# Ordering around the normalised MoE input: the ScalarE inverse-RMS and scaled copy of the residual, and the TensorE entry to the expert loops

A Trainium2 kernel in raw Bass, reviewed for correctness before it was run.

## The reference

~~~python
import math
import jax, jax.numpy as jnp
from jax import lax
import numpy as np
D_MODEL = 2048
BATCH = 1
SEQ = 256
DEPTH = 1
CHUNK = 64
HEAD_DIM = 128
SWA_Q_HEADS = 8
SWA_KV_HEADS = 2
WINDOW = 128
WINDOW_CHUNKS = WINDOW // CHUNK
SB_HEADS = 8
SB_BLOCK = 128
DN_HEADS = 8
DN_CONV = 4
SWA_Q_W = SWA_Q_HEADS * HEAD_DIM
SWA_KV_W = SWA_KV_HEADS * HEAD_DIM
SB_W = SB_HEADS * HEAD_DIM
DN_W = DN_HEADS * HEAD_DIM
IN_WIDTHS = (SWA_Q_W, SWA_KV_W, SWA_KV_W,
             SB_W, SB_W, SB_W,
             3 * DN_W, DN_HEADS, DN_HEADS, DN_W,
             D_MODEL, D_MODEL, D_MODEL)
N_IN = sum(IN_WIDTHS)
N_GROUPS = 4
EXPERTS_PER_GROUP = 8
N_EXPERTS = N_GROUPS * EXPERTS_PER_GROUP
TOP_K = 2
D_EXPERT = 512
MOE_BLOCK = 128
PLE_DIM = 256
kernel_name = "hybrid_swa_stickbreak_gdn_hiermoe"
def rms_norm(x, gain, eps=1e-6):
    xf = x.astype(jnp.float32)
    y = xf * lax.rsqrt(jnp.mean(xf * xf, axis=-1, keepdims=True) + eps)
    return (y * gain.astype(jnp.float32)).astype(x.dtype)
def l2_norm(x, eps=1e-6):
    return x * lax.rsqrt(jnp.sum(x * x, axis=-1, keepdims=True) + eps)
def sliding_window_sink_attention(q, k, v, q_gain, k_gain, sinks):
    B, S, Hq, d = q.shape
    Hkv = k.shape[2]
    G = Hq // Hkv
    nC = S // CHUNK
    q = rms_norm(q, q_gain).astype(jnp.float32)
    k = rms_norm(k, k_gain).astype(jnp.float32)
    v = v.astype(jnp.float32)
    qc = q.reshape(B, nC, CHUNK, Hkv, G, d)
    kc = k.reshape(B, nC, CHUNK, Hkv, d)
    vc = v.reshape(B, nC, CHUNK, Hkv, d)
    def band(t):
        parts = [jnp.pad(t, ((0, 0), (j, 0), (0, 0), (0, 0), (0, 0)))[:, :nC]
                 for j in range(WINDOW_CHUNKS - 1, -1, -1)]
        return jnp.concatenate(parts, axis=2)
    kb, vb = band(kc), band(vc)
    offs = jnp.repeat(jnp.arange(WINDOW_CHUNKS - 1, -1, -1), CHUNK)
    valid = (jnp.arange(nC)[:, None] - offs[None, :]) >= 0
    scores = jnp.einsum('bcqhgd,bckhd->bchgqk', qc, kb) * (d ** -0.5)
    scores = jnp.where(valid[None, :, None, None, None, :], scores, -jnp.inf)
    sink = sinks.astype(jnp.float32).reshape(Hkv, G)[None, None, :, :, None, None]
    m = jnp.maximum(jnp.max(scores, axis=-1, keepdims=True), sink)
    e = jnp.exp(scores - m)
    probs = e / (jnp.sum(e, axis=-1, keepdims=True) + jnp.exp(sink - m))
    out = jnp.einsum('bchgqk,bckhd->bcqhgd', probs, vb)
    return out.reshape(B, S, Hq * d)
def stick_breaking_attention(q, k, v, q_gain, k_gain):
    B, S, H, d = q.shape
    q = rms_norm(q, q_gain).astype(jnp.float32) * (d ** -0.5)
    k = rms_norm(k, k_gain).astype(jnp.float32)
    v = v.astype(jnp.float32)
    outs = []
    for start in range(0, S, SB_BLOCK):
        end = start + SB_BLOCK
        z = jnp.einsum('bqhd,bkhd->bhqk', q[:, start:end], k[:, :end])
        causal = jnp.arange(end)[None, :] < (start + jnp.arange(SB_BLOCK))[:, None]
        log_not = jnp.where(causal, jax.nn.log_sigmoid(-z), 0.0)
        between = lax.cumsum(log_not, axis=3, reverse=True) - log_not
        a = jnp.where(causal, jnp.exp(jax.nn.log_sigmoid(z) + between), 0.0)
        outs.append(jnp.einsum('bhqk,bkhd->bqhd', a, v[:, :end]))
    return jnp.concatenate(outs, axis=1).reshape(B, S, H * d)
def causal_depthwise_conv(x, w):
    K = w.shape[0]
    S = x.shape[1]
    xp = jnp.pad(x, ((0, 0), (K - 1, 0), (0, 0)))
    y = xp[:, 0:S] * w[0]
    for j in range(1, K):
        y = y + xp[:, j:j + S] * w[j]
    return y
def gated_delta_net(q, k, v, a, b, z, a_log, dt_bias, out_gain):
    B, S, H, d = q.shape
    nC = S // CHUNK
    f32 = jnp.float32
    q = l2_norm(q.astype(f32)) * (d ** -0.5)
    k = l2_norm(k.astype(f32))
    v = v.astype(f32)
    beta = jax.nn.sigmoid(b.astype(f32))
    g = -jnp.exp(a_log.astype(f32)) * jax.nn.softplus(a.astype(f32) + dt_bias.astype(f32))
    def chunks(t):
        return t.reshape(B, nC, CHUNK, H, -1).transpose(0, 3, 1, 2, 4)
    qc, kc, vc = chunks(q), chunks(k), chunks(v)
    bc = chunks(beta[..., None])[..., 0]
    gc = lax.cumsum(chunks(g[..., None])[..., 0], axis=3)
    idx = jnp.arange(CHUNK)
    lower_incl = idx[:, None] >= idx[None, :]
    strict = idx[:, None] > idx[None, :]
    decay = jnp.exp(jnp.where(lower_incl, gc[..., :, None] - gc[..., None, :], -jnp.inf))
    kbeta = kc * bc[..., None]
    n_mat = -jnp.where(strict, jnp.einsum('bhncd,bhnkd->bhnck', kbeta, kc) * decay, 0.0)
    t_mat = jnp.eye(CHUNK, dtype=f32) + n_mat
    power = n_mat
    for _ in range(int(math.log2(CHUNK)) - 1):
        power = power @ power
        t_mat = t_mat + t_mat @ power
    u = t_mat @ (vc * bc[..., None])
    w = t_mat @ (kbeta * jnp.exp(gc)[..., None])
    attn_qk = jnp.where(lower_incl, jnp.einsum('bhncd,bhnkd->bhnck', qc, kc) * decay, 0.0)
    g_last = gc[..., -1]
    def step(state, xs):
        q_i, k_i, u_i, w_i, a_i, g_i, gl_i = xs
        v_new = u_i - w_i @ state
        o = (q_i * jnp.exp(g_i)[..., None]) @ state + a_i @ v_new
        state = (state * jnp.exp(gl_i)[..., None, None]
                 + jnp.einsum('bhck,bhcv->bhkv', k_i * jnp.exp(gl_i[..., None] - g_i)[..., None], v_new))
        return state, o
    xs = tuple(jnp.moveaxis(t, 2, 0) for t in (qc, kc, u, w, attn_qk, gc, g_last))
    state0 = jnp.zeros((B, H, d, d), f32)
    _, o = lax.scan(step, state0, xs)
    o = o.transpose(1, 0, 3, 2, 4).reshape(B, S, H, d)
    o = rms_norm(o, out_gain) * jax.nn.silu(z.astype(f32).reshape(B, S, H, d))
    return o.reshape(B, S, H * d)
def hierarchical_moe(h, w_group, b_group, w_router, b_router, w_gate, w_up, w_down):
    B, S, D = h.shape
    N = B * S
    hf = h.reshape(N, D)
    group_logits = (hf @ w_group).astype(jnp.float32) + b_group.astype(jnp.float32)
    group_probs = jax.nn.softmax(group_logits, axis=-1)
    group_idx = jnp.argmax(group_logits, axis=-1)
    group_p = jnp.take_along_axis(group_probs, group_idx[:, None], axis=1)[:, 0]
    exp_logits = ((hf @ w_router).astype(jnp.float32) + b_router.astype(jnp.float32)).reshape(
        N, N_GROUPS, EXPERTS_PER_GROUP)
    in_group = jnp.take_along_axis(exp_logits, group_idx[:, None, None], axis=1)[:, 0]
    top_vals, top_idx = lax.top_k(in_group, TOP_K)
    weights = jax.nn.softmax(top_vals, axis=-1) * group_p[:, None]
    expert_id = group_idx[:, None] * EXPERTS_PER_GROUP + top_idx
    M = N * TOP_K
    flat_e = expert_id.reshape(M)
    order = jnp.argsort(flat_e)
    sorted_e = flat_e[order]
    sorted_tok = order // TOP_K
    counts = jnp.bincount(flat_e, length=N_EXPERTS)
    padded = (counts + MOE_BLOCK - 1) // MOE_BLOCK * MOE_BLOCK
    pad_end = jnp.cumsum(padded)
    pad_start = pad_end - padded
    start = jnp.cumsum(counts) - counts
    dest = pad_start[sorted_e] + jnp.arange(M) - start[sorted_e]
    n_blocks = (M + N_EXPERTS * (MOE_BLOCK - 1) + MOE_BLOCK - 1) // MOE_BLOCK
    P = n_blocks * MOE_BLOCK
    buf_tok = jnp.zeros((P,), jnp.int32).at[dest].set(sorted_tok.astype(jnp.int32))
    x_buf = hf[buf_tok].reshape(n_blocks, MOE_BLOCK, D)
    block_e = jnp.minimum(jnp.searchsorted(pad_end, jnp.arange(n_blocks) * MOE_BLOCK, side='right'),
                          N_EXPERTS - 1)
    def expert_block(args):
        xb, e = args
        hid = jax.nn.silu(xb @ w_gate[e]) * (xb @ w_up[e])
        return hid @ w_down[e]
    y_buf = lax.map(expert_block, (x_buf, block_e)).reshape(P, D)
    y_sorted = y_buf[dest]
    w_sorted = weights.reshape(M)[order].astype(y_sorted.dtype)
    y = jax.ops.segment_sum(y_sorted * w_sorted[:, None], sorted_tok, num_segments=N)
    return y.reshape(B, S, D)
def setup_inputs(seed: int = 0) -> dict:
    key = jax.random.key(seed)
    ks = jax.random.split(key, 32)
    f32 = jnp.float32
    def normal(i, shape, fan_in):
        return jax.random.normal(ks[i], shape, f32) * (fan_in ** -0.5)
    def gain(i, shape):
        return 1.0 + 0.02 * jax.random.normal(ks[i], shape, f32)
    L = DEPTH
    return {
        "x": jax.random.normal(ks[0], (BATCH, SEQ, D_MODEL), f32),
        "p": jax.random.normal(ks[1], (DEPTH, BATCH, SEQ, PLE_DIM), f32),
        "mix_norm": gain(2, (L, D_MODEL)),
        "w_in": normal(3, (L, D_MODEL, N_IN), D_MODEL),
        "swa_q_norm": gain(4, (L, HEAD_DIM)),
        "swa_k_norm": gain(5, (L, HEAD_DIM)),
        "swa_sinks": 0.5 * jax.random.normal(ks[6], (L, SWA_Q_HEADS), f32),
        "sb_q_norm": gain(7, (L, HEAD_DIM)),
        "sb_k_norm": gain(8, (L, HEAD_DIM)),
        "dn_conv": normal(9, (L, DN_CONV, 3 * DN_W), DN_CONV),
        "dn_a_log": jnp.log(jax.random.uniform(ks[10], (L, DN_HEADS), f32, 1.0, 8.0)),
        "dn_dt_bias": 0.1 * jax.random.normal(ks[11], (L, DN_HEADS), f32),
        "dn_out_norm": gain(12, (L, HEAD_DIM)),
        "w_branch_a": normal(13, (L, SWA_Q_W, D_MODEL), SWA_Q_W),
        "w_branch_b": normal(14, (L, SB_W, D_MODEL), SB_W),
        "w_branch_c": normal(15, (L, DN_W, D_MODEL), DN_W),
        "w_out": normal(16, (L, D_MODEL, D_MODEL), D_MODEL),
        "ffn_norm": gain(17, (L, D_MODEL)),
        "w_group": normal(18, (L, D_MODEL, N_GROUPS), D_MODEL),
        "b_group": 0.01 * jax.random.normal(ks[19], (L, N_GROUPS), f32),
        "w_router": normal(20, (L, D_MODEL, N_EXPERTS), D_MODEL),
        "b_router": 0.01 * jax.random.normal(ks[21], (L, N_EXPERTS), f32),
        "w_e_gate": normal(22, (L, N_EXPERTS, D_MODEL, D_EXPERT), D_MODEL),
        "w_e_up": normal(23, (L, N_EXPERTS, D_MODEL, D_EXPERT), D_MODEL),
        "w_e_down": normal(24, (L, N_EXPERTS, D_EXPERT, D_MODEL), D_EXPERT),
        "ple_norm": gain(25, (L, D_MODEL)),
        "w_ple_gate": normal(26, (L, D_MODEL, D_MODEL), D_MODEL),
        "w_ple_proj": normal(27, (L, PLE_DIM, D_MODEL), PLE_DIM),
    }
def reference(x, p, mix_norm, w_in, swa_q_norm, swa_k_norm, swa_sinks, sb_q_norm, sb_k_norm,
              dn_conv, dn_a_log, dn_dt_bias, dn_out_norm, w_branch_a, w_branch_b, w_branch_c,
              w_out, ffn_norm, w_group, b_group, w_router, b_router, w_e_gate, w_e_up, w_e_down,
              ple_norm, w_ple_gate, w_ple_proj):
    B, S, _ = x.shape
    split_at = [int(c) for c in np.cumsum(IN_WIDTHS)[:-1]]
    for i in range(DEPTH):
        xn = rms_norm(x, mix_norm[i])
        proj = xn @ w_in[i]
        (aq, ak, av, bq, bk, bv, c_qkv, c_a, c_b, c_z, g_a, g_b, g_c) = jnp.split(proj, split_at, axis=-1)
        out_a = sliding_window_sink_attention(
            aq.reshape(B, S, SWA_Q_HEADS, HEAD_DIM), ak.reshape(B, S, SWA_KV_HEADS, HEAD_DIM),
            av.reshape(B, S, SWA_KV_HEADS, HEAD_DIM), swa_q_norm[i], swa_k_norm[i], swa_sinks[i])
        out_b = stick_breaking_attention(
            bq.reshape(B, S, SB_HEADS, HEAD_DIM), bk.reshape(B, S, SB_HEADS, HEAD_DIM),
            bv.reshape(B, S, SB_HEADS, HEAD_DIM), sb_q_norm[i], sb_k_norm[i])
        c_qkv = jax.nn.silu(causal_depthwise_conv(c_qkv, dn_conv[i]))
        cq, ck, cv = jnp.split(c_qkv, 3, axis=-1)
        out_c = gated_delta_net(
            cq.reshape(B, S, DN_HEADS, HEAD_DIM), ck.reshape(B, S, DN_HEADS, HEAD_DIM),
            cv.reshape(B, S, DN_HEADS, HEAD_DIM), c_a, c_b, c_z, dn_a_log[i], dn_dt_bias[i], dn_out_norm[i])
        merged = (jax.nn.sigmoid(g_a) * (out_a.astype(xn.dtype) @ w_branch_a[i])
                  + jax.nn.sigmoid(g_b) * (out_b.astype(xn.dtype) @ w_branch_b[i])
                  + jax.nn.sigmoid(g_c) * (out_c.astype(xn.dtype) @ w_branch_c[i]))
        x = x + merged @ w_out[i]
        x = x + hierarchical_moe(rms_norm(x, ffn_norm[i]), w_group[i], b_group[i], w_router[i],
                                 b_router[i], w_e_gate[i], w_e_up[i], w_e_down[i])
        ple_gate = jax.nn.sigmoid(rms_norm(x, ple_norm[i]) @ w_ple_gate[i])
        x = x + ple_gate * (p[i] @ w_ple_proj[i])
    return x
_drawn_inputs = setup_inputs
def setup_inputs(seed=0):
    import zlib
    import numpy as np
    out = dict(_drawn_inputs(seed))
    spreads = {}
    factors = {'swa_q_norm': 6.576,
     'swa_k_norm': 5.509,
     'swa_sinks': 8.0,
     'sb_q_norm': 19.036,
     'sb_k_norm': 10.722,
     'dn_dt_bias': 3.016,
     'dn_out_norm': 4.706,
     'b_group': 5.133,
     'b_router': 16.931,
     'ple_norm': 58.367,
     'ffn_norm': 2.801}
    for name, (base, spread) in spreads.items():
        noise = np.random.default_rng([zlib.crc32(name.encode()), seed]).standard_normal(out[name].shape)
        drawn = base * np.exp(spread * noise) if base else spread * noise
        out[name] = __import__('jax').numpy.asarray(drawn.astype(out[name].dtype))
    for name, factor in factors.items():
        out[name] = (out[name] * factor).astype(out[name].dtype)
    return out
~~~

## The kernel before

This version failed with a data race:

~~~text
RaceCondition: Single-core race (core 0)
READ(rs2) without proper synchronization with prior op WRITE(rs2) which is Activation instruction #618, but this READ is only synchronized with Activation instructions through #617.
Prior Instruction I-7403 : ACT Activation out=[dt.float32@rs2_set+4:[[8, 128], [1, 2]]] in=[dt.float32@rs2_set+4:[[8, 128], [1, 2]], 0, -0.5, 0] func=ActivationFunctionType.Exp  update:S[act_step]++1
Current Instruction I-7404 : ACT Activation out=[dt.float32@hp_set:[[4096, 128], [1, 2048]]] in=[dt.float32@x_tok_set:[[4096, 128], [1, 16], [16, 128]], 0, dt.float32@rs2_set+4:[[8, 128], [1, 1]], 0] func=ActivationFunctionType.Copy  update:S[h_tok]++1
~~~

Parts that the change does not touch are left out, as marked.

~~~python
import concourse.bass as bass
from concourse import mybir
from contextlib import ExitStack
F32 = mybir.dt.float32
F32R = mybir.dt.float32r
I32 = mybir.dt.int32
ALU = mybir.AluOpType
ACT = mybir.ActivationFunctionType
AX = mybir.AxisListType
ds = bass.ds
P = 128
D = 2048
KT = D // P
S = 256
TT = S // P
CH = 64
NCH = S // CH
NH = 8
SWQ, SWK, SWV = 0, 1024, 1280
SBQ, SBK, SBV = 1536, 2560, 3584
DNQ, DNK, DNV, DNAB, DNZ = 4608, 5632, 6656, 7680, 7696
GATE = 8720
N_IN = GATE + 3 * D
NE, NG, EPG = 32, 4, 8
DE = 512
WIN = 32
NSLOT = 2 * S
PLE = 256
HS = P ** -0.5
EPS = 1e-6
BIG = 1e30
F_NGC, F_BETA, F_BEG, F_KD, F_SINK, F_EGL, F_CONV = 0, 2, 4, 6, 8, 9, 13
NF = 25
SMALL = 20
EXP_LN_SET = 6
PAIRS, PRO = 4, 4
NG_U, NU = 72, 88
# ... lines 38 to 43 left out
TRANSPOSE_AT = (26, 44, 62, 73)
PL_PIECE = (0, 1, 3, 4)
CHUNK_BANK = (0, 1, 2, 3, 4, 5, 0, 1)
ACC_BANK = (6, 4, 2, 0)
CHUNK_ORDER = (0, 1, 4, 5, 2, 3, 6, 7)
def hybrid_trunk(nc, x, p, mix_norm, w_in, swa_q_norm, swa_k_norm, swa_sinks, sb_q_norm, sb_k_norm, dn_conv,
# ... lines 50 to 52 left out
    with ctx:
        def sb(name, shape, dt=F32):
            return ctx.enter_context(nc.sbuf_tensor(name, shape, dt))
# ... lines 56 to 68 left out
        def sem(name):
            name = base.get(name, (name, 0))[0]
            if name not in sems:
                sems[name] = ctx.enter_context(nc.semaphore(name))
# ... lines 73 to 150 left out
        pple = mo[:, 0:4096].rearrange("p (t n) -> p t n", t=TT)
        h_tok = hp[:, :].rearrange("p (t k c) -> p t k c", t=TT, k=KT)
        h_rows = hp[:, :].rearrange("p (t n) -> p t n", t=TT)
        x_n = hp[:, :].rearrange("p (t n) -> p t n", t=TT)
# ... lines 155 to 177 left out
        NPL = 8
# ... lines 179 to 182 left out
        bank = [ctx.enter_context(nc.psum_tensor(f"bank{i}", [P, 512], F32)) for i in range(8)]
# ... lines 184 to 296 left out
        def _(pool):
# ... lines 298 to 304 left out
            pool.memset(masksw[:], 0.0)
            pool.drain()
            pool.tensor_copy(iota[:], ioi).then_inc(sem("iota"), 1)
            sel_(out=ident[:], in_=ident[:], compare_op=ALU.not_equal, fill=1.0, base=0, pattern=[[-1, P]],
# ... lines 309 to 317 left out
            sel_(out=sufc, in_=ones[:], compare_op=ALU.is_gt, fill=0.0, base=0, pattern=[[-1, P]], channel_multiplier=1)
            pool.drain()
            pool.memset(capdn[0:CH, CH:P], -BIG)
            pool.memset(nmask[0:CH, CH:P], 0.0)
            pool.memset(cumc[0:CH, CH:P], 0.0)
            pool.drain()
            pool.memset(sufc[CH:P, 0:CH], 0.0)
            pool.memset(masksw[CH:P, 1, CH:P], -BIG)
            pool.drain()
            pool.memset(masksw[0:CH, 0, CH:P], -BIG)
            pool.memset(masksw[0:CH, 2, CH:P], -BIG)
            pool.drain()
            pool.memset(masksw[:, 1, 0:CH], -BIG)
            pool.tensor_scalar(desc[:, 0:NG], iota[:, 0:NG], -1.0, float(NG), ALU.mult, ALU.add)
            pool.tensor_scalar(desc[:, NG:NG + NE], iota[:, 0:NE], -1.0, float(NE), ALU.mult, ALU.add)
            pool.tensor_scalar(thr[:], iota[0:NE, 0:8], float(WIN), float(WIN), ALU.mult, ALU.add)
            pool.drain().then_inc(sem("consts"), 1)
            def lo(p, t):
                pool.wait_ge(*event("w_hi", t + 1))
# ... lines 337 to 345 left out
            pool.tensor_copy(abh[:], abw)
            pool.drain()
            pool.tensor_tensor(abl[:], abw, abh[:], ALU.subtract).then_inc(sem("ab_parts"), 1)
        @block.tensor
        def _(pe):
# ... lines 351 to 615 left out
                    pe.wait_ge(*event("x1", 2 * n - 2))
                for j in range(4):
                    if n == 0:
                        pe.wait_ge(*event("mT_lo", 2 * j + 2))
                    unit(out_units(n)[j], bank[2 * (n % 2):2 * (n % 2) + 2], lambda k, t: mh[:, k, tok(t)],
                         lambda k, t: ml[:, k, tok(t)], 4 * j, j == 0, j == 3)
                    if n == 0 and j == 0:
                        merged_transposes(3)
                    if n and j == 1:
                        x1_transposes(n - 1)
                    if n and j == 2:
                        part_logits(n - 1)
            x1_transposes(3)
            pe.wait_ge(*event("lT", 1))
            for t in range(TT):
                pe.wait_ge(*event("x1T", 7 + t))
                logits = bank[7][:, t * 36:t * 36 + 36]
                mm(logits, lT[:, t * P:t * P + P], ident[0:NG + NE, 0:NG + NE], start=True, stop=False)
                for k in range(4):
                    m = mm(logits, x1T[1][:, k, t * P:t * P + P], wr[:, 12 + k, :], start=False, stop=(k == 3))
            m.then_inc(sem("logits"), 1)
            pe.wait_ge(*event("p_in", 32))
            for j in range(2):
                for t in range(TT):
                    m = pe.transpose(bank[0][:, (2 * j + t) * P:(2 * j + t) * P + P], pin[:, t, j * P:j * P + P], ident[:])
            m.then_inc(sem("pT_mm"), 1)
            pe.wait_ge(*event("chosen", 1))
            O = rt[:, 6]
            mm(bank[7][:, 0:32], upper[:], O[:, 0, :], start=True, stop=False, skip_group_check=True)
            mm(bank[7][:, 32:64], upper[:], O[:, 1, :], start=False, stop=False, skip_group_check=True)
            mm(bank[7][:, 32:64], ones[:], O[:, 0, :], start=False, stop=False, skip_group_check=True)
            mm(bank[6][0:NE, 128:256], O[:, 0, :], ones[:], start=True, stop=False)
            mm(bank[6][0:NE, 128:256], O[:, 1, :], ones[:], start=False, stop=True).then_inc(sem("counts"), 1)
            pe.wait_ge(*event("windows", 1))
            for t in range(TT):
                mm(bank[7][:, t * 32:t * 32 + 32], cntb, upper[0:NE, 0:NE], start=False, stop=(t == 1),
                   skip_group_check=True)
            mm(bank[2][:, 0:32], cntb, upper[0:NE, 0:NE], start=True, stop=True)
            mm(bank[2][:, 32:64], nwb, upper[0:NE, 0:NE], start=True, stop=True)
            mm(bank[2][:, 64:96], nwb, ident[0:NE, 0:NE], start=True, stop=True).then_inc(sem("slots"), 1)
            def combine(v, t):
                if t == 0:
                    pe.wait_ge(*event("y", v))
                pe.wait_ge(*event("x2", 2 * v - 1 + t))
                for j in range(4):
                    m = mm(bank[4 + j][:], swT[32 * j:32 * j + 32, t, :], ysb[32 * j:32 * j + 32, :], start=True, stop=True)
                return m
            def window(v, gate_full, full, odd, last):
                pe.wait_ge(*event("selw", v))
                pe.wait_ge(*event("hidden", v))
                for t in range(TT):
                    for j in range(4):
                        m = mm(bank[0][32 * j:32 * j + 32, :], selw[:, t, :], h_rows[:, t, 512 * j:512 * j + 512],
                               start=(t == 0), stop=(t == 1))
                m.then_inc(sem("xg_mm"), 1)
                combine(v, 0).then_inc(sem("c_mm"), 1)
                pe.wait_ge(*event("xg", v))
                for q in range(4):
                    m = pe.transpose(bank[1][:, q * P:q * P + P], xg[:, q * P:q * P + P], ident[:])
                m.then_inc(sem("xw_mm"), 1)
                pe.wait_ge(*event("xw", v))
                for i, b in ((0, 0), (1, 0), (2, 1), (3, 1)):
                    piece, n = (i + 6 * odd, gate_full) if i < 2 else (i, full)
                    pe.wait_ge(*event(f"mfull{piece}", n))
                    for k in range(8):
                        for j in range(4):
                            m = mm(bank[b][32 * j:32 * j + 32, 0:P], xw[:, 8 * (i % 2) + k, :],
                                   m_gu[piece][:, k, j * P:j * P + P], start=(i % 2 == 0 and k == 0),
                                   stop=(i % 2 == 1 and k == 7))
                            if last and i == 2 and k == 0 and j == 0:
                                m.then_inc(sem("mused1"), 1)
                    if i == 1:
                        m.then_inc(sem("gate_mm"), 1)
                        combine(v, 1).then_inc(sem("c_mm"), 1)
                    elif i == 3:
                        m.then_inc(sem("up_mm"), 1)
                    elif last:
                        m.then_inc(sem(f"mused{i}"), 1)
                pe.wait_ge(*event("sw", v))
                for t in range(TT):
                    m = pe.transpose(bank[2][:, t * P:t * P + P], sw[:, t, :], ident[:])
                    if last and t == 0:
                        m.then_inc(sem("mused3"), 1)
                m.then_inc(sem("swT_mm"), 1)
                pe.wait_ge(*event("swT", v))
                pe.wait_ge(*event("hidden", v + 1))
                pe.transpose(bank[2][:, S:S + P], hh, ident[:]).then_inc(sem("hT_mm"), 1)
                pe.wait_ge(*event("hidT", v))
                for i in range(2):
                    pe.wait_ge(*event(f"mfull{4 + i}", full))
                    for a in range(2):
                        for j in range(4):
                            c = 2 * i + a
                            m = mm(bank[3][32 * j:32 * j + 32, :], hT[:, 32 * c:32 * c + 32],
                                   m_down[i][:, 0, a, j * 512:j * 512 + 512], start=(c == 0), stop=(c == 3))
                    if i == 1:
                        m.then_inc(sem("y_mm"), 1)
                    elif last:
                        m.then_inc(sem("mused4"), 1)
            def expert(h, odd):
                e = 2 * h + odd
                gate_full, full = (h + 1) * 16, (e + 1) * 16
                more = pe.value_load(jobs[0:1, 0, ds(e, 1)], min_val=0, max_val=7)
                w0 = pe.value_load(jobs[0:1, 1, ds(e, 1)], min_val=0, max_val=64)
                with pe.If(more > 0):
                    with pe.Fori(0, more) as w:
                        window(w0 + w + 1, gate_full, full, odd, False)
                window(w0 + more + 1, gate_full, full, odd, True)
            def ple_part(n):
                for t in range(TT):
                    for j in range(2):
                        m = mm(bank[t][:], kT_sw[:, j, t * P:t * P + P], wpp[:, j, ds(n * 512, 512)],
                               start=(j == 0), stop=(j == 1))
                m.then_inc(sem("pple_mm"), 1)
            pe.wait_ge(*event("jobs", 1))
            pe.wait_ge(*event("pT", 1))
            pe.wait_ge(*event("wpp_in", 16))
            with pe.Fori(0, 2) as h:
                for odd in range(2):
                    expert(h, odd)
                    ple_part(2 * h + odd)
            with pe.Fori(2, NE // 2) as h:
                for odd in range(2):
                    expert(h, odd)
            more = pe.value_load(jobs[0:1, 0, NE - 1:NE], min_val=0, max_val=7)
            w0 = pe.value_load(jobs[0:1, 1, NE - 1:NE], min_val=0, max_val=64)
            def last_rows(i):
                t, j = i // 4, i % 4
                if i >= 6:
                    pe.wait_ge(*event("x3_lo", i - 5))
                mm(bank[CHUNK_BANK[i]][:], swT[32 * j:32 * j + 32, t, :], ysb[32 * j:32 * j + 32, :], start=True, stop=True)\
                    .then_inc(sem("last_mm"), 1)
            def chunk_T(i):
                t, j = i // 4, i % 4
                pe.wait_ge(*event("x2_last", i + 1))
                for k in range(4):
                    m = pe.transpose(bank[CHUNK_BANK[i]][:, k * P:k * P + P],
                                     x_tok[:, t, (4 * j + k) * P:(4 * j + k) * P + P], ident[:])
                m.then_inc(sem("x3T_in"), 1)
            def ple_mm(u, t, product, ks=range(8), first=False, last=False):
                x_, w_ = ((x3h, plh[u % 2]), (x3l, plh[u % 2]), (x3h, pll[u % 4]))[product]
                for k in ks:
                    m = mm(bank[ACC_BANK[u // 2] + t][:], x_[:, 8 * (u % 2) + k, t * P:t * P + P], w_[:, k, :],
                           start=(first and k == 0), stop=(last and k == 7))
                return m
            pe.wait_ge(*event("y", w0 + more + 2))
            pe.wait_ge(*event("x2", 2 * (w0 + more) + 3))
            for i in range(6):
                last_rows(i)
            for i in range(6):
                chunk_T(i)
            last_rows(6)
            last_rows(7)
            for q in range(4):
                u, ks = q // 2, range(4 * (q % 2), 4 * (q % 2) + 4)
                pe.wait_ge(*event("p_hi", q + 1))
                if q == 1:
                    chunk_T(6)
                    chunk_T(7)
                for product in range(2):
                    for t in range(TT):
                        pe.wait_ge(*event(("x3_hi", "x3_lo")[product], CHUNK_ORDER.index(4 * t + q) + 1))
                        m = ple_mm(u, t, product, ks, first=(q == 0 and product == 0))
                if q % 2:
                    m.then_inc(sem("plh_used"), 1)
            for u in range(2):
                pe.wait_ge(*event("p_lo", u + 1))
                for t in range(TT):
                    m = ple_mm(u, t, 2, last=(u == 1))
                m.then_inc(sem("ple_used"), 1)
            for u in range(2, NPL - 1):
                pe.wait_ge(*event("p_hi", 2 * u + 2))
                for product in range(3):
                    if product == 2:
                        pe.wait_ge(*event("p_lo", u + 1))
                    for t in range(TT):
                        m = ple_mm(u, t, product, first=(u % 2 == 0 and product == 0), last=(u % 2 == 1 and product == 2))
                    if product == 1:
                        m.then_inc(sem("plh_used"), 1)
                m.then_inc(sem("ple_used"), 1)
            pe.wait_ge(*event("p_hi", 16))
            for t in range(TT):
                for product in range(3):
                    if product == 2:
                        pe.wait_ge(*event("p_lo", 8))
                    m = ple_mm(NPL - 1, t, product, last=(product == 2))
                m.then_inc(sem("ple_used"), 1)
        def bc(ap, shape):
            return ap.to_broadcast(shape)
        @block.scalar
        def _(act):
            def f(out, in_, func, **kw):
                return act.activation(out, in_, func, **kw)
            def load_exp_ln():
                act.add_instruction(mybir.InstLoadActFuncSet(act_func_set_id=EXP_LN_SET, name=nc.get_next_instruction_name(),
                                                             engine=mybir.EngineType.Activation))
            def inverse_root(to, of, scale):
                f(to, of, ACT.Ln, scale=scale, bias=epsb[:, 0:1])
                act.drain()
                return f(to, to, ACT.Exp, scale=-0.5)
            load_exp_ln()
            def mean_squares(ready):
                for t in range(TT):
                    f(dump, x_tok[:, t, :], ACT.Square, accum_out=rs2[:, t:t + 1])
                    act.drain()
                inverse_root(rs2[:, 4:6], rs2[:, 0:2], 1.0 / D).then_inc(sem(ready), 1)
            act.wait_ge(*event("x_in", 16))
            act.wait_ge(*event("eps", 1))
            mean_squares("x_rms")
            def hi(h, s):
                p, before = s % PAIRS, 0 if isinstance(h, int) and h < 0 else 1 + 2 * h + s // PAIRS
                act.wait_ge(*event(f"full{p}", 16 * (before + 1)))
                f(wh[p][:], slot[p], ACT.Copy).then_inc(sem("w_hi"), 1)
            hi(-1, 0)
            hi(-1, 1)
            for i in range(8):
                t, k = i // 4, 4 * (i % 4)
                act.wait_ge(*event("xnT", i + 1))
                f(xh[:, k:k + 4, t * P:t * P + P], xnT[:, k:k + 4, t * P:t * P + P], ACT.Copy).then_inc(sem("x_hi"), 1)
            hi(-1, 2)
            hi(-1, 3)
            act.wait_ge(*event("abT", 1))
            f(abT[0:16, :], bank[7][0:16, 0:S], ACT.Copy).then_inc(sem("abT_sb"), 1)
            act.wait_ge(*event("tile_mm", 2))
            f(sq_sb, bank[0][:], ACT.Square).then_inc(sem("ksw_sq"), 1)
            hi(0, 0)
            act.wait_ge(*event("ksw_ss", 1))
            inverse_root(r_sb, bank[2][:], 1.0 / P).then_inc(sem("ksw_rt"), 1)
            hi(0, 1)
            act.wait_ge(*event("tile_mm", 4))
            f(sq_dn, bank[1][:], ACT.Copy).then_inc(sem("v_raw"), 1)
# ... lines 847 to 851 left out
            f(gt[:, 5, :].rearrange("p (t h) -> p t h", t=TT), ab_psum[:, :, 8:16], ACT.Exp, scale=-1.0)
            act.drain()
            f(gt[:, 1, :], gt[:, 1, :], ACT.Exp, scale=-1.0)
            act.drain()
            f(gt[:, 1, :], gt[:, 1, :], ACT.Ln, bias=1.0).then_inc(sem("ab_sp"), 1)
            act.wait_ge(*event("gc_sb", 1))
# ... lines 858 to 860 left out
            def decay_rows(i):
                act.wait_ge(*event("diag_mm", i + 1))
                t, hq = i // 4, (i // 2) % 2
                f(Gb[:, 4 * hq:4 * hq + 4, t * P:t * P + P], bank[4][:].rearrange("p (h n) -> p h n", h=4), ACT.Copy)
                act.drain().then_inc(sem("Gb"), 1)
                if i == 6:
                    f(head[:, F_EGL:F_EGL + 4, :], Gb.rearrange("p h (c s) -> p c h s", c=NCH)[:, :, :, CH - 1], ACT.Exp)\
# ... lines 868 to 873 left out
            def mix(n, evac, hi, sigmoid_conv):
                act.drain()
                f(sq_sb, raw_sb[:, :, :].rearrange("p a s -> p (a s)"), ACT.Square).then_inc(sem("sb_sq"), 1)
                act.wait_ge(*event("dn_silu", n))
# ... lines 878 to 894 left out
                f(za, bank[3][:, 0:384], ACT.Abs)
                act.drain()
                f(za, za, ACT.Exp, scale=-1.0)
                act.drain()
                f(za, za, ACT.Ln, bias=1.0).then_inc(sem("sb_ln"), 1)
                act.wait_ge(*event("dn_diff", n))
                f(decT, decT, ACT.Exp).then_inc(sem("dn_dec"), 1)
                f(eG, Gb[:, ds(n - 1, 1), :].rearrange("p a s -> p (a s)"), ACT.Exp).then_inc(sem("dn_eg"), 1)
                act.wait_ge(*event("dn_kv", n))
                for t in range(TT):
                    f(kbg[:, t * P:t * P + P], bank[6][:, t * P:t * P + P], ACT.Copy, scale=hs[:, F_BEG + t:F_BEG + t + 1])
                    f(vb[:, t * P:t * P + P], bank[6][:, S + t * P:S + t * P + P], ACT.Copy,
                      scale=hs[:, F_BETA + t:F_BETA + t + 1])
                    i = f(kdec[:, t * P:t * P + P], bank[6][:, t * P:t * P + P], ACT.Copy,
                          scale=hs[:, F_KD + t:F_KD + t + 1])
                i.then_inc(sem("dn_kbg"), 1)
                hi(4)
                act.wait_ge(*event("sw_max", n))
                f(smx[:, 0:P], smx[:, 0:P], ACT.Exp, bias=sm[:, 2:3], accum_out=sm[:, 4:5])
                f(smx[:, P:3 * P], smx[:, P:3 * P], ACT.Exp, bias=sm[:, 3:4], accum_out=sm[:, 5:6])
                f(sm[:, 6:8], sm[:, 2:4], ACT.Exp, bias=hs[:, F_SINK:F_SINK + 1]).then_inc(sem("sw_exp"), 1)
                act.wait_ge(*event("sb_amin", n))
                f(am, am, ACT.Exp).then_inc(sem("sb_a"), 1)
                evac(2)
                act.wait_ge(*event("dn_p", n))
                f(pm, bank[7][:, 0:S], ACT.Copy).then_inc(sem("dn_roundp"), 1)
                act.wait_ge(*event("sw_prT", n))
                f(pT, bank[4][:, 0:384], ACT.Copy).then_inc(sem("sw_pT"), 1)
                hi(5)
                for r in range(5):
                    act.wait_ge(*event("dn_sqr", 6 * n - 5 + r))
                    f(pm, bank[7][:, 0:S], ACT.Copy).then_inc(sem("dn_roundp"), 1)
                    if r == 0:
                        act.wait_ge(*event("sw_av", n))
                        f(outs[:, 0, ds(n - 1, 1), :].rearrange("p a s -> p (a s)"), bank[5][:, 0:S], ACT.Copy)\
                            .then_inc(sem("sw_out"), 1)
                    if r == 3:
                        hi(6)
                    if r == 4:
                        f(ez, raw_z, ACT.Sigmoid).then_inc(sem("z_sig"), 1)
                        sigmoid_conv()
                    if r == 2:
                        evac(3)
                        act.wait_ge(*event("sb_av", n))
                        f(outs[:, 1, ds(n - 1, 1), :].rearrange("p a s -> p (a s)"), bank[5][:, S:2 * S], ACT.Copy)\
                            .then_inc(sem("sb_out"), 1)
                act.wait_ge(*event("dn_w", n))
                f(nwT, bank[7][:, 0:S], ACT.Copy, scale=-1.0).then_inc(sem("dn_nw"), 1)
                evac(4)
                hi(7)
                evac(5)
                hi(8)
                act.wait_ge(*event("dn_sz", n))
                evac(6)
                act.wait_ge(*event("dn_ds", 4 * n))
                f(sq_dn[:, 0:S], bank[4][:, 0:S], ACT.Square).then_inc(sem("dn_osq"), 1)
                hi(9)
                evac(7)
                act.wait_ge(*event("dn_oss", n))
                inverse_root(r_dn[:, 0:S], bank[2][:, 0:S], 1.0 / P).then_inc(sem("dn_ort"), 1)
            def conv_sig(n):
                act.wait_ge(*event("dn_conv", n))
                f(ex, cv, ACT.Sigmoid).then_inc(sem("dn_sig"), 1)
            for s in range(8):
                hi(0, s + 2)
                evacuate(s, 0)
                if 1 <= s < 5:
                    decay_rows(2 * s - 2)
                if s == 5:
                    conv_sig(1)
            with act.Fori(1, NH) as h:
                mix(h, lambda s: evacuate(s, h), lambda s: hi(h, s), lambda: conv_sig(h + 1))
            def unit_hi(u):
                act.wait_ge(*event(f"ufull{u % PAIRS}", 16 * (u // PAIRS + 1)))
                f(uh[u % PAIRS], unit_slot[u % PAIRS], ACT.Copy).then_inc(sem("u_hi"), 1)
            def first_units(s):
                if s in (2, 3, 5, 6):
                    unit_hi(s if s < 4 else s - 1)
            mix(NH, lambda s: None, first_units, lambda: None)
            def sig(i):
                act.wait_ge(*event("unit_mm", gate_units(i)[3] + 1))
                if i:
                    act.wait_ge(*event("merging", 2 * i))
                for t in range(TT):
                    f(esig[t], bank[2 * (i % 2) + t][:], ACT.Sigmoid).then_inc(sem("gsig"), 1)
            def merged_hi(n):
                for t in range(TT):
                    act.wait_ge(*event("mT_in", 2 * n + t + 1))
                    f(mh[:, 4 * n:4 * n + 4, t * P:t * P + P], bank[6 + t][:].rearrange("p (k n) -> p k n", k=4), ACT.Copy)\
                        .then_inc(sem("mT_hi"), 1)
            def x1_squares(n):
                for t in range(TT):
                    act.wait_ge(*event("x1", 2 * n + t + 1))
                    f(ysb, x_tok[:, t, n * 512:n * 512 + 512], ACT.Square,
                      accum_out=sm[:, 4 * t + n:4 * t + n + 1])
                    act.drain()
            unit_hi(6)
            unit_hi(7)
            act.wait_ge(*event("head", NH + 1))
            for b in range(3):
                f(oh[:, b, :, :], outs[:, b, :, :], ACT.Copy).then_inc(sem("o_hi"), 1)
            sig(0)
            for u in range(8, NU):
                if u % 6 == 1 and 13 <= u <= 73:
                    sig((u - 7) // 6)
                if u - 3 in TRANSPOSE_AT:
                    merged_hi(TRANSPOSE_AT.index(u - 3))
                if u == 76:
                    load_exp_ln()
                if u in (83, 87):
                    x1_squares((u - 83) // 4)
                unit_hi(u)
            x1_squares(2)
            act.wait_ge(*event("lT_mm", 1))
            f(lT, bank[6][0:NG + NE, 0:S], ACT.Copy).then_inc(sem("lT"), 1)
            x1_squares(3)
            for t in range(TT):
                f(sm[:, 8 + 4 * t:12 + 4 * t], sm[:, 4 * t:4 * t + 4], ACT.Copy, accum_out=rs2[:, t:t + 1])
            act.drain()
            inverse_root(rs2[:, 4:6], rs2[:, 0:2], 1.0 / D).then_inc(sem("x1_rms"), 1)
            for t in range(TT):
                f(h_tok[:, t, :, :], x_tok[:, t, :].rearrange("p (c k) -> p k c", k=KT), ACT.Copy,
                  scale=rs2[:, 4 + t:5 + t]).then_inc(sem("h_tok"), 1)
            act.wait_ge(*event("maxes", 1))
            f(rsm[:, 8, :], rsm[:, 7, :], ACT.Exp)
            for t in range(TT):
                f(lg[:, t, 0:NG], lg[:, t, 0:NG], ACT.Exp, bias=rsm[:, 6, t:t + 1], accum_out=rsm[:, 9, t:t + 1])
            act.drain().then_inc(sem("gexps"), 1)
            def window(v):
                act.wait_ge(*event("xg_mm", v))
                f(xg, bank[0][:], ACT.Copy).then_inc(sem("xg"), 1)
                act.wait_ge(*event("gate_mm", v))
                f(eg, bank[0][:, 0:P], ACT.Sigmoid).then_inc(sem("gate_sig"), 1)
                act.wait_ge(*event("swT_mm", v))
                f(swT, bank[2][:, 0:S].rearrange("p (t n) -> p t n", t=TT), ACT.Copy).then_inc(sem("swT"), 1)
                act.wait_ge(*event("hT_mm", v))
                f(hT, bank[2][:, S:S + P], ACT.Copy).then_inc(sem("hidT"), 1)
                act.wait_ge(*event("y_mm", v))
                f(ysb, bank[3][:], ACT.Copy).then_inc(sem("y"), 1)
            act.wait_ge(*event("jobs", 1))
            with act.Fori(0, NE) as e:
                more = act.value_load(jobs[0:1, 0, ds(e, 1)], min_val=0, max_val=7)
                w0 = act.value_load(jobs[0:1, 1, ds(e, 1)], min_val=0, max_val=64)
                with act.Fori(0, more + 1) as w:
                    window(w0 + w + 1)
                act.drain().then_inc(sem("mused5"), 1)
            def chunk_hi(i):
                t, j = i // 4, i % 4
                act.wait_ge(*event("x3T_in", i + 1))
                f(x3h[:, 4 * j:4 * j + 4, t * P:t * P + P], bank[CHUNK_BANK[i]][:].rearrange("p (k n) -> p k n", k=4), ACT.Copy)\
                    .then_inc(sem("x3_hi"), 1)
            def ple_hi(q):
                u, half = q // 2, q % 2
                if half == 0:
                    act.wait_ge(*event(f"plfull{PL_PIECE[u % 4]}", 16 * (u // 4 + 1)))
                    if u >= 2:
                        act.wait_ge(*event("plh_used", u - 1))
                        act.wait_ge(*event("p_lo", u - 1))
                for k in range(4 * half, 4 * half + 4):
                    i = f(plh[u % 2][:, k, :], pl_slot[u % 4][:, k, :], ACT.Copy,
                          scale=ngp[:, 8 * (u % 2) + k:8 * (u % 2) + k + 1])
                i.then_inc(sem("p_hi"), 1)
            chunk_hi(0)
            chunk_hi(1)
            ple_hi(0)
            chunk_hi(4)
            chunk_hi(5)
            ple_hi(1)
            chunk_hi(2)
            chunk_hi(3)
            chunk_hi(6)
            chunk_hi(7)
            ple_hi(2)
            ple_hi(3)
            load_exp_ln()
            for t in range(TT):
                f(dump3, x_tok[:, t, :], ACT.Square, accum_out=rs2[:, t:t + 1])
                act.drain()
            inverse_root(rs2[:, 4:6], rs2[:, 0:2], 1.0 / D)
            act.drain()
            for q in range(4, 8):
                ple_hi(q)
            for n in range(4):
                for t in range(TT):
                    act.wait_ge(*event("ple_used", 2 * n + 2 if n < 3 else 8 + t))
                    if n:
                        act.wait_ge(*event("result", 2 * n - 1 + t))
                    f(pe_e[t], bank[ACC_BANK[n] + t][:], ACT.Sigmoid, scale=rs2[:, 4 + t:5 + t]).then_inc(sem("ple_sig"), 1)
                for q in range(4 * n + 8, min(4 * n + 12, 2 * NPL)):
                    ple_hi(q)
        @block.vector
        def _(dve):
            tt, ts, stt = dve.tensor_tensor, dve.tensor_scalar, dve.scalar_tensor_tensor
            def nxt():
                dve.drain()
            dve.memset(epsb[:], EPS).then_inc(sem("eps"), 1)
            dve.memset(raw_dn[:, :, 0:3], 0.0)
            dve.wait_ge(*event("iota", 1))
            def evac_T(to, evac, g):
                for i in range(8):
                    t, k = i // 4, 4 * (i % 4)
                    dve.wait_ge(*event(evac + "_in", i + 1))
                    tt(to[:, k:k + 4, t * P:t * P + P], bank[2 + i % 4][:].rearrange("p (k n) -> p k n", k=4),
                       bc(g[:, k:k + 4].unsqueeze(2), [P, 4, P]), ALU.mult).then_inc(sem(evac), 1)
            dve.wait_ge(*event("x_rms", 1))
            for t in range(TT):
                ts(x_n[:, t, :], x_tok[:, t, :], rs2[:, 4 + t:5 + t], None, ALU.mult).then_inc(sem("x_n"), 1)
            dve.wait_ge(*event("ng_in", 16))
            evac_T(xnT, "xnT", ng)
            def lo(p, t):
                dve.wait_ge(*event("w_hi", t + 1))
                tt(wl[p][:], slot[p], wh[p][:], ALU.subtract).then_inc(sem("v_lo"), 1)
            lo(2, 2)
            lo(3, 3)
            dve.wait_ge(*event("small_in", 16 * SMALL))
            for part in range(3):
                c = F_CONV + 4 * part
                dve.tensor_copy(head[:, c:c + 4, :], convw[:, 8 * part:8 * part + 8, :].rearrange("p h j -> p j h"))
            ts(gains[:, 5:6], gains[:, 2:3], HS, None, ALU.mult)
            ts(gains[:, 6:7], gains[:, 0:1], HS, None, ALU.mult)
            dve.wait_ge(*event("rows_bc", 1))
            dve.tensor_copy(rb[:, 0:60], bank[6][:, 0:60]).then_inc(sem("rb"), 1)
            nxt()
            dve.tensor_copy(head[:, F_SINK, :], rb[:, 16:24])
            dve.wait_ge(*event("ksw_rt", 1))
            stt(kT_sw[:].rearrange("p g s -> p (g s)"), bank[0][:], gains[:, 1:2], r_sb, ALU.mult, ALU.mult)\
                .then_inc(sem("kT_sw"), 1)
            lo(0, 4)
            dve.wait_ge(*event("ab_tok", 1))
            tth = lambda a: a.rearrange("p (t h) -> p t h", t=TT)
            g_ = lambda i: tth(gt[:, i, :])
            tt(g_(0), ab_psum[:, :, 0:8], bc(rb[:, 0:8].unsqueeze(1), [P, TT, 8]), ALU.add).then_inc(sem("ab_v"), 1)
            dve.wait_ge(*event("ab_sp", 1))
            stt(g_(2), g_(0), 0.0, g_(1), ALU.max, ALU.add)
            ts(gt[:, 5, :], gt[:, 5, :], 1.0, None, ALU.add)
            nxt()
# ... lines 1131 to 1165 left out
            dve.wait_ge(*event("vt_sw", 1))
            dve.drain().then_inc(sem("head"), 1)
            def tap(j, n):
                if j == 0:
# ... lines 1170 to 1183 left out
            def mix(n, next_tap, next_silu, lo):
                one = ds(n - 1, 1)
                dve.drain()
                dve.tensor_copy(hs[:], head[:, 0:F_CONV, one].rearrange("p f a -> p (f a)"))
                dve.tensor_copy(v_sw, vt_sw[:, ds((n - 1) // 4, 1), :].rearrange("p a s -> p (a s)"))
# ... lines 1189 to 1196 left out
                G = Gb[:, one, :].rearrange("p a s -> p (a s)")
# ... lines 1198 to 1343 left out
            R = lambda i: rsm[:, i, :]
# ... lines 1345 to 1390 left out
            O = rt[:, 6]
# ... lines 1392 to 1422 left out
            dve.memset(ysb, 0.0)
            dve.drain().then_inc(sem("y"), 1)
            dve.engine_nop().then_inc(sem("hidden"), 1)
            dve.engine_nop().then_inc(sem("x2"), 1)
# ... lines 1427 to 1514 left out
_INS = ["x", "p", "mix_norm", "w_in", "swa_q_norm", "swa_k_norm", "swa_sinks", "sb_q_norm", "sb_k_norm", "dn_conv",
# ... lines 1516 to 1518 left out
def kernel(**inputs):
# ... lines 1520 to 1524 left out
    for name in _INS:
        a = _np.ascontiguousarray(inputs[name])
        arrays[f"in_{name}"] = a
        args.append(nc.dram_tensor(f"in_{name}", a.shape, mybir.dt.from_np(a.dtype), kind="ExternalInput").ap())
    args.append(nc.dram_tensor("out_0", (1, S, D), F32, kind="ExternalOutput").ap())
# ... lines 1530 to 1533 left out
~~~

## The change

The change orders the scalar engine's inverse RMS of the post-attention residual ahead of the scaled copies that use it, by draining the engine between the Exp that writes `rs2[:, 4:6]` and the two `h_tok` activations. It also makes the tensor engine wait for both halves of the normalised tokens before the expert loops gather rows from them. The arithmetic and the layout stay as they were.

~~~diff
--- before.py
+++ after.py
@@ -727,8 +727,9 @@
                         m = mm(bank[t][:], kT_sw[:, j, t * P:t * P + P], wpp[:, j, ds(n * 512, 512)],
                                start=(j == 0), stop=(j == 1))
                 m.then_inc(sem("pple_mm"), 1)
             pe.wait_ge(*event("jobs", 1))
+            pe.wait_ge(*event("h_tok", 2))
             pe.wait_ge(*event("pT", 1))
             pe.wait_ge(*event("wpp_in", 16))
             with pe.Fori(0, 2) as h:
                 for odd in range(2):
@@ -1011,8 +1012,9 @@
             for t in range(TT):
                 f(sm[:, 8 + 4 * t:12 + 4 * t], sm[:, 4 * t:4 * t + 4], ACT.Copy, accum_out=rs2[:, t:t + 1])
             act.drain()
             inverse_root(rs2[:, 4:6], rs2[:, 0:2], 1.0 / D).then_inc(sem("x1_rms"), 1)
+            act.drain()
             for t in range(TT):
                 f(h_tok[:, t, :, :], x_tok[:, t, :].rearrange("p (c k) -> p k c", k=KT), ACT.Copy,
                   scale=rs2[:, 4 + t:5 + t]).then_inc(sem("h_tok"), 1)
             act.wait_ge(*event("maxes", 1))
~~~

## The check

The check is the build for the chip, then a run in the instruction-level simulator with its race detector on. The run must end, and the outputs must be finite and agree with the reference within bounds. The ways it can end:

A. it passes
B. a data race: two accesses to the same memory (SBUF, PSUM or DRAM) that nothing orders, a PSUM bank conflict among them
C. a semaphore race: a wait that different increments can meet, or an increment or clear that is not ordered with a wait and can change what the wait sees
D. deadlock or hang: instructions wait on each other for ever, whether the build finds the cycle, the simulator stops, or the run times out
E. NaN or inf turns up in an output or on the way
F. wrong values: finite, but they differ from the reference by more than the check allows
G. a read of memory that was never written or still holds another tile's data, or an access out of bounds
H. the build refuses the kernel: no space, an operand or instruction that the hardware rules do not allow, or a check of the builder such as low-precision accumulation
I. the chip stops the program with an error

## The review, before the run

**`rs2`, the reported race.** ACT writes `rs2[:, 4:6]` in the last Exp of `inverse_root`. ACT then reads `rs2[:, 4 + t:5 + t]` as a pointer scale.
- The new `act.drain()` sits between them and covers t=0 and t=1.
- The detector accepts a drain as same-engine order. Inside `inverse_root`, Ln and Exp on the same two columns are separated only by `act.drain()`, and that pair was not flagged.
- The final norm uses the same form: `inverse_root(...)`, then `act.drain()`, then sigmoids scaled by `rs2`.
- The increment of `x1_rms` stays on the Exp, so its other waiters see no change.
- The later rewrite of `rs2` in the final norm follows ACT's own drains. It also follows `maxes`, which DVE should raise after its use of the scale.

**`hp` from ACT to PE.** ACT writes `h_tok`. PE reads the same bytes as `h_rows[:, t, 512 * j:...]` in `window`.
- Previously the visible waits included `jobs`, `selw` and `hidden`, none of which the printed lines show to follow the ACT copies. `gexps` would, because it rides on a drain after them, but whether `jobs` follows it lies in lines left out.
- `pe.wait_ge(*event("h_tok", 2))` now precedes the first `expert` call.
- Each of the two copies increments by one, outside any loop, so the count reaches 2 exactly. Nothing rewrites the tokens between experts in the code shown, so one wait is enough.

**`x_tok`, write after read.** ACT reads `x_tok` for the copies while DVE later adds expert output into it. DVE's update needs `c_mm`. PE issues `c_mm` inside `window`, after the new wait, so the chain ACT → PE → DVE is closed. Before the copies, `x1_squares(n)` waits for `x1` up to 2·3+2 = 8, so x1 is complete.

**`hp`, write after read.** An earlier content is `x_n`, read by PE transposes. ACT has waited for `xnT` 1 to 8, which DVE raises after those transposes. Any other alias of `hp` lies in omitted lines. A buffer such as `x1T[1]` inside `hp` would matter, since the logits matmuls read it and ACT does not wait for `logits`. The visible views of `hp` are only `h_tok`, `h_rows` and `x_n`.

**Deadlock.** The copies need `x1` and `lT_mm`, both from work PE issues before its new wait. They do not need `maxes`, `jobs` or anything PE does after it. ACT then waits for `maxes`, which DVE derives from logits PE has already issued. No cycle appears.

**Semaphores.** `h_tok` is raised by ACT alone at this site, in order. If `base` maps it onto a shared semaphore with an offset, `event` is the common translation. No new semaphore is created.

**Layout.** The tool message shows input `[1,16],[16,128]` into a contiguous 2048. Column 128k+c therefore receives feature 16c+k, and the transposes consume blocks of 128 columns as k. This is self-consistent and unchanged.

**`ysb` and `sm`.** `x1_squares` dumps into `ysb` with a drain after each. DVE's `dve.memset(ysb, 0.0)` belongs to the later routing phase, after ACT's statistics. `sm[:, 0:8]` is drained before the row sums read it. The old run got through those instructions without a report.

**Numerics.** Only waits were added, so values equal what the earlier program intended. The drain and the wait cannot produce NaN or an unwritten read.

**Least trusted place.** The old run stopped at ACT instruction #619 or so, therefore what the routing, expert and PLE phases do after it was left unchecked there. The write into `hp` and the DVE code for routing, partly omitted, could still hold a second race. The visible chains close, and the PE wait shows that the consumer of `hp` was considered as well as the reported operand.

Chances: A 73%, B 14%, C 2%, D 2%, E 1%, F 5%, G 1%, H 1%, I 1%.

Forecast: A

## The result

The version passed the check. It also gave the right result on a Trainium2 chip.

## Why

**The reported pair.** The earlier try is decisive here. It failed with ACT's Exp writing `rs2` columns 4 and 5 as Activation instruction #618, and the first Copy reading column 4 as its scale while ordered only through #617.

The number fits the code. `inverse_root` has `act.drain()` between its Ln and its Exp, so that drain covers the Ln and everything before it. Nothing covered the Exp itself. Its `.then_inc(sem("x1_rms"), 1)` serves waiters on the semaphore, and ACT does not wait on it.

The new `act.drain()` stands after the Exp and before `for t in range(TT):`, so it orders both copies, the reads of column 4 and of column 5. The other edit is a wait on the tensor engine and cannot order two ACT instructions, so the drain is what removed this report.

The final norm already had the same form: `inverse_root(...)`, `act.drain()`, and later sigmoids with `scale=rs2[:, 4 + t:5 + t]`. The first norm needs no drain for its consumer, because there DVE reads `rs2` after `dve.wait_ge(*event("x_rms", 1))`.

**From the copies to the gather.** The copies write `hp` through `h_tok`. In `window`, PE reads it through `h_rows[:, t, 512 * j:512 * j + 512]` for both t. Each copy raises `h_tok` by one, outside any `Fori` loop, so `pe.wait_ge(*event("h_tok", 2))` is met only when both halves are written. It stands before both expert loops and the tail. No write to `hp` is visible after the copies, so one wait serves all trips.

**No cycle.** In PE's order the x1 transposes, the logits, the counts and the slots all come before the new wait. In ACT's order the copies come after `lT_mm` and the last `x1` wait, and before `maxes` and `jobs`. The copies therefore need only work that PE issues ahead of its wait.

**Numbers.** The change adds one drain and one wait. No operand, shape or scale differs, and the result was right in the check and on the chip.

**Slips that would have broken it (not run).**
- A drain placed ahead of `inverse_root`, or between the two copies, would leave the first copy in the reported race.
- A wait for 1 on `h_tok` would leave the t=1 half without an order from that line.
- A wait for 3 could not be met by the two increments shown.
- A PE wait on `h_tok` set ahead of the x1 matmuls would hang. PE would wait there for ACT's copies, and the copies wait for `x1`, which needs the matmuls behind that wait.

**Not settled.** No run shown here has the drain without the PE wait. The visible waits in `window` on `selw` and `hidden` do not show that PE already followed the copies, but the DVE code that raises them is not all printed. The PE wait is sufficient for that order by the code; whether the detector would have complained without it is open. The order of DVE's residual updates against ACT's reads of `x_tok` also runs through lines left out, and there only the pass speaks.

## On a chip

A simulator pass with the race detector covers the orders of the paths that this run executed, under the simulator's model, and does not by itself show the chip's timing; here the chip run also gave the right result. The Trainium skill's VectorE page supports the need for an order there: it reports a ScalarE accumulator output (the Exp here writes its ordinary output) read stale when the next operation uses it as its scale with no semaphore between. The cures that page measured are a semaphore, an intervening operation and forced strict ordering; that a drain instruction waits for the engine to go fully idle is stated on the skill's PSUM page. Whether the version without the drain goes wrong on the chip was not run.

## The review in hindsight

The forecast was right. The deciding step was "The new `act.drain()` sits between them and covers t=0 and t=1", backed by the observation that Ln and Exp inside `inverse_root` are separated only by a drain and were not flagged. That used the failed run as evidence of what the detector accepts. Tracing `hp` on to PE, instead of stopping at the reported operand, checked the second edit as well.

Two small flaws stand out. "DVE's update needs `c_mm`" is stated as fact though that DVE code is not printed. "The old run got through those instructions without a report" sits in a paragraph that also leans on `dve.memset(ysb, 0.0)`. Nothing shows that the old run reached that memset, so the sentence supports only the ACT statistics before the reported pair.

## What to carry to other kernels

When an engine computes a per-partition scale and uses it in its own next instruction, look for a drain or a wait between the last write and the first use; an increment on the producer orders nothing by itself, since something has to wait on it. A drain ahead of a helper's final step covers the earlier steps and not the final one, so check each call whose result the same engine reads. After such a fix, follow the consumer's output to the next engine and count increments against the wait, and place the wait behind everything the producer still needs from the waiting engine.
